# A change to a kernel

A Trainium2 kernel in Tile. Each change is traced through the code before it is run; then its result is given, and at the end why.

## The inputs

From the reference program:

~~~python
D_MODEL = 1024
BATCH = 1
SEQ = 512
DEPTH = 2
CHUNK = 64
QBLK = 128
POOL_WIDTH = D_MODEL
POOL_GROUPS = 4
POOL_GROUP = POOL_WIDTH // POOL_GROUPS
POOL_WINDOWS = (2, 4, 8, 16)
DIFF_QK_DIM = 128
DIFF_V_DIM = 2 * DIFF_QK_DIM
DIFF_HEADS = D_MODEL // DIFF_V_DIM
DIFF_QK_WIDTH = DIFF_HEADS * 2 * DIFF_QK_DIM
DIFF_V_WIDTH = DIFF_HEADS * DIFF_V_DIM
ROT_DIM = DIFF_QK_DIM // 4
ROPE_THETA = 500000.0
N_BRANCHES = 2
IN_WIDTH = POOL_WIDTH + 2 * DIFF_QK_WIDTH + DIFF_V_WIDTH + N_BRANCHES * D_MODEL
FFN_HIDDEN = -(-8 * D_MODEL // (3 * 256)) * 256
NORM_EPS = 1e-6
kernel_name = "hybrid_pool_diffattn_gated_block"
_drawn_inputs = setup_inputs
def setup_inputs(seed: int = 0) -> dict:
    key = jax.random.key(seed)
    ks = jax.random.split(key, 16)
    f32 = jnp.float32
    nrm = lambda k, shp, std: jax.random.normal(k, shp, f32) * std
    return {
        "x": jax.random.normal(ks[0], (BATCH, SEQ, D_MODEL), f32),
        "norm1_g": 1.0 + nrm(ks[1], (DEPTH, D_MODEL), 0.02),
        "w_in": nrm(ks[2], (DEPTH, D_MODEL, IN_WIDTH), D_MODEL ** -0.5),
        "q_norm_g": 1.0 + nrm(ks[3], (DEPTH, DIFF_QK_DIM), 0.02),
        "k_norm_g": 1.0 + nrm(ks[4], (DEPTH, DIFF_QK_DIM), 0.02),
        "lam_q1": nrm(ks[5], (DEPTH, DIFF_QK_DIM), 0.1),
        "lam_k1": nrm(ks[6], (DEPTH, DIFF_QK_DIM), 0.1),
        "lam_q2": nrm(ks[7], (DEPTH, DIFF_QK_DIM), 0.1),
        "lam_k2": nrm(ks[8], (DEPTH, DIFF_QK_DIM), 0.1),
        "subln_g": 1.0 + nrm(ks[9], (DEPTH, DIFF_V_DIM), 0.02),
        "pool_w": nrm(ks[10], (DEPTH, POOL_GROUPS, POOL_GROUP, POOL_GROUP), POOL_GROUP ** -0.5),
        "pool_scale": 1.0 + nrm(ks[11], (DEPTH, POOL_WIDTH), 0.02),
        "w_out": nrm(ks[12], (DEPTH, D_MODEL, D_MODEL), D_MODEL ** -0.5),
        "norm2_g": 1.0 + nrm(ks[13], (DEPTH, D_MODEL), 0.02),
        "w_ffn_in": nrm(ks[14], (DEPTH, D_MODEL, 2 * FFN_HIDDEN), D_MODEL ** -0.5),
        "w_ffn_out": nrm(ks[15], (DEPTH, FFN_HIDDEN, D_MODEL), FFN_HIDDEN ** -0.5),
    }
def setup_inputs(seed=0):
    import zlib
    import numpy as np
    out = dict(_drawn_inputs(seed))
    spreads = {}
    factors = {'q_norm_g': 6.743,
     'k_norm_g': 6.864,
     'lam_k2': 4.866,
     'subln_g': 5.255,
     'pool_scale': 4.975,
     'norm2_g': 3.154}
    for name, (base, spread) in spreads.items():
        noise = np.random.default_rng([zlib.crc32(name.encode()), seed]).standard_normal(out[name].shape)
        drawn = base * np.exp(spread * noise) if base else spread * noise
        out[name] = __import__('jax').numpy.asarray(drawn.astype(out[name].dtype))
    for name, factor in factors.items():
        out[name] = (out[name] * factor).astype(out[name].dtype)
    return out
~~~

## The kernel

This version passes the check below. Parts that the changes do not touch are left out, as marked.

~~~python
import heapq
import math
from contextlib import ExitStack
import concourse.bass as bass
import concourse.tile as tile
from concourse import mybir
from concourse.masks import make_identity
from concourse._compat import with_exitstack
F32 = mybir.dt.float32
F32R = mybir.dt.float32r
BF16 = mybir.dt.bfloat16
AF = mybir.ActivationFunctionType
ALU = mybir.AluOpType
AX = mybir.AxisListType
PSUM = bass.MemoryType.PSUM
P = 128
D = 1024
S = 512
L = 2
NT = S // P
KD = D // P
QK = 128
VD = 256
CHUNK = 64
ROT = 32
HALF = ROT // 2
THETA = 500000.0
FF = 2816
EPS = 1e-6
WINDOWS = (2, 4, 8, 16)
MASKED = -3.0e38
RAWS, SPLITS = 7, 6
WARM = 8
GROUPS = (0, 4, 8, 12, 16)
PRODUCTS = (1, 4, 5, 6, 2, 7, 3)
LOADS = {1: (0, 0), 4: (1, 4), 5: (1, 0), 2: (0, 4)}
UNITS = {(0, 2): [(-1, 0)], (0, 7): [(-1, 1)], (0, 3): [(-1, 2)], (1, 1): [(-1, 3)],
         (1, 7): [(0, 0)], (1, 3): [(0, 1)], (2, 1): [(0, 2)], (2, 4): [(0, 3)],
         (2, 7): [(1, 0)], (2, 3): [(1, 1)], (3, 1): [(1, 2)], (3, 4): [(1, 3)],
         (3, 7): [(2, 0)], (3, 3): [(2, 1)], (4, 1): [(2, 2)], (4, 7): [(2, 3)]}
ODD = 20
HIDDEN_AT = {ODD: ("m",), 0: ("mj", "u"), 4: ("pr", "m"), 8: ("mj", "u"), 12: ("pr", "m"), 16: ("mj", "u")}
R_QG, R_LAM = 0, 256
ORDER = (3, 2, 1, 0)
SCORE_WAIT, PROB_WAIT, AV_WAIT, NORM_WAIT, MERGE_WAIT = 33600, 25200, 11400, 15000, 15000
QK_AWAY, SCORE_AWAY, PROB_AWAY, AV_AWAY, MERGE_AWAY = 28000, 26000, 32000, 18000, 24000
NORMED, ROTATED, JOINED, GATED, SUMMED, GATE = 7200, 2400, 2400, 4800, 9600, 2400
HIDDEN_DELAYS = (26000, 28000), (8000, 14000)
def weight_plan():
    plan = []
    def block(name, layer, cols, k0=0, k1=KD):
        for k in range(k0, k1, 2):
            plan.append((name, layer, (k, k + 1), cols))
    def span(*parts):
        return [c for a, n in parts for c in range(a, a + n)]
    def qk(j):
        return span((1024 + 256 * j, 256), (2048 + 256 * j, 256))
    def vg(j):
        return span((3072 + 256 * j, 256), (5120 + 256 * j, 256))
    def ug(j):
        return span((256 * j, 256), (4096 + 256 * j, 256))
    def gate_up(f):
        return span((P * f, 256), (FF + P * f, 256))
    for layer in range(L):
        for i, j in enumerate(ORDER):
            block("w_in", layer, qk(j))
            if i >= 2:
                for cb in range(2):
                    k = 2 * ORDER[i - 2]
                    block("w_out", layer, span((512 * cb, 512)), k, k + 2)
            block("w_in", layer, vg(j))
            if i:
                block("w_in", layer, ug(ORDER[i - 1]))
        block("w_in", layer, ug(ORDER[3]))
        ks = [2 * j + a for j in ORDER[2:] for a in range(2)]
        for d in range(4):
            plan.append(("w_out", layer, ks, span((P * d, P), (P * (d + 4), P))))
        for k in range(4):
            plan.append(("w_ffn_in", layer, (k, k + 4), gate_up(ODD)))
        def out(f0, pairs):
            for i in pairs:
                plan.append(("w_ffn_out", layer, range(f0, f0 + 4), span((256 * i, 256))))
        def quarter(f0, side, k0, h):
            plan.append(("w_ffn_in", layer, (k0 + 2 * h, k0 + 2 * h + 1), gate_up(f0 + 2 * side)))
        for g, f0 in enumerate(GROUPS):
            for n in PRODUCTS:
                for h in range(2 if n in LOADS else 0):
                    quarter(f0, *LOADS[n], h)
                for source, i in UNITS.get((g, n), ()):
                    if source < 0:
                        if not i % 2:
                            block("w_ffn_out", layer, span((256 * i, 512)), ODD, ODD + 2)
                    else:
                        out(GROUPS[source], (i,))
        out(GROUPS[-2], range(4))
        out(GROUPS[-1], range(4))
    return plan
# ... lines 98 to 108 left out
):
    nc = tc.nc
    const = ctx.enter_context(tc.tile_pool(name="const", bufs=1))
    sb = ctx.enter_context(tc.tile_pool(name="sb", bufs=1))
    ps = ctx.enter_context(tc.tile_pool(name="ps", bufs=1, space=PSUM))
    hbm = ctx.enter_context(tc.tile_pool(name="hbm", bufs=1, space=bass.MemoryType.DRAM))
    def mm_ps():
        return ps.tile([P, 512], F32, name="mm", tag="mm", bufs=8)
    s_ps = tr_ps = mm_ps
    const.tile([P, 32], F32, name="pad")
    ident = const.tile([P, P], F32, name="ident")
    tab = const.tile([P, 2 * NT * ROT + 4 * 16], F32, name="tab")
    mhalf = const.tile([P, 4], F32, name="mhalf")
    scale = const.tile([P, 3 * L * KD + 4 * L], F32, name="scale")
    lam_tile = const.tile([P, 3 * L], F32, name="lam")
    neglam = [lam_tile[:, i:i + 1] for i in range(L)]
    l2s = [lam_tile[:, L + 2 * i:L + 2 * i + 2] for i in range(L)]
    cos_t = tab[:, :NT * ROT].rearrange("p (t r) -> p t r", t=NT)
    sin_t = tab[:, NT * ROT:2 * NT * ROT].rearrange("p (t r) -> p t r", t=NT)
    inv_t = tab[:, 2 * NT * ROT:].rearrange("p (j c) -> p j c", j=4)
    for tag, width, bufs in (("ss", 1, 4), ("r", 4, 4), ("ss4", 4, 4), ("st", 2, 4), ("mx", 2, 4), ("rc", 2, 4), ("sso", 1, 4),
                             ("head", 16, 2), ("stats", 24, 2)):
        sb.tile([P, width], F32, name=tag, tag=tag, bufs=bufs)
    sb.tile([P, 4, 4, ROT], F32, name="m12", tag="m12")
    halves = [sb.tile([P, 2, S], F32, name=f"res{i}", tag=f"res{i}") for i in range(KD // 2)]
    res = [halves[d // 2][:, d % 2, :] for d in range(KD)]
    lams = [sb.tile([P, 2, 2, QK], F32, name="lv", tag="up", bufs=2) for i in range(L)]
    sb.tile([P, 16 + S], F32, name="us", tag="us", bufs=2)
    def spread(row):
        return row.partition_broadcast(P)
    rotary, rms_rows = {}, {}
    def gain_column(layer, i):
        k = 3 * L * KD + 4 * layer + i
        return scale[:, k:k + 1]
    def head_gains(layer):
        g = sb.tile([P, 2, S], F32, name="hg", tag="hg")
        rms_rows[layer] = g[:, 1, :]
        cs, sn = rotary[layer] = [g[:, 0, i * VD:(i + 1) * VD].rearrange("p (a t r) -> p a t r", a=2, t=NT) for i in range(2)]
        row = sb.tile([P, 2, ROT], F32, name="gr", tag="m12")
        for a in range(2):
            nc.sync.dma_start(row[:, a, :], spread(rows[layer][R_QG + QK * a:R_QG + QK * a + ROT]))
        for a in range(2):
            def times(to, table, gains):
                nc.gpsimd.tensor_tensor(to, table, gains.unsqueeze(1).broadcast_to(list(table.shape)), op=ALU.mult)
# ... lines 153 to 158 left out
    def lambdas():
        for layer in range(L):
            lam_init = 0.8 - 0.6 * math.exp(-0.3 * layer)
            lv, nl = lams[layer], neglam[layer]
            lp = sb.tile([P, 2, QK], F32, name="lp", tag="qn", bufs=3)
            nc.vector.tensor_mul(lp, lv[:, :, 0, :], lv[:, :, 1, :])
            l2 = l2s[layer]
            nc.vector.tensor_reduce(l2, lp, axis=AX.X, op=ALU.add)
            nc.scalar.activation(l2, l2, AF.Exp)
            nc.vector.tensor_sub(nl, l2[:, 1:2], l2[:, 0:1])
            nc.vector.tensor_scalar_add(nl, nl, -lam_init)
    plan = weight_plan()
    at = [0]
    transfers = []
    def split(hi, lo, src):
        return nc.scalar.copy(hi, src), nc.vector.tensor_sub(lo, src, hi.bitcast(F32))
    def split_half(hi, lo, src):
        half = nc.scalar.activation(hi, src, AF.Copy, scale=0.5)
        return half, nc.vector.scalar_tensor_tensor(lo, src, 0.5, hi.bitcast(F32), op0=ALU.mult, op1=ALU.subtract)
    def loaded():
        i = at[0]
        at[0] += 1
        raw = sb.tile([P, 2, 512], F32, name="raw", tag="raw", bufs=RAWS)
        transfers.append(nc.sync.dma_start(raw.rearrange("p a b -> p (a b)"), wts[i]))
        return raw, i
    made = [None, None]
    def parts(raw, piece_no=None):
        hi = sb.tile([P, 2, 512], F32R, name="whi", tag="whi", bufs=SPLITS)
        lo = sb.tile([P, 2, 512], F32R, name="wlo", tag="wlo", bufs=SPLITS)
        if piece_no is None:
            made[:] = split(hi, lo, raw)
        else:
            nc.scalar.copy(hi, raw)
            made[0] = nc.scalar.activation(lo, raw, AF.Copy, scale=-1.0)
            nc.gpsimd.dma_start(lo.rearrange("p a b -> p (a b)"), wts[piece_no], accum_op=ALU.add)
        return hi, lo
    def rows_of(pair, n=2):
        hi, lo = (x.rearrange("p a b -> p (a b)").rearrange("p (k c) -> p k c", k=n) for x in pair)
        return [(hi[:, k, :], lo[:, k, :]) for k in range(n)]
    def piece(n=2, by_dma=False):
        raw, i = loaded()
        return rows_of(parts(raw, i if by_dma else None), n)
    def wblock(n):
        return [pair for _ in range(n // 2) for pair in piece()]
    clock = [0]
    waiting = []
    count = [0]
    running = [False]
    def later(delay, what):
        heapq.heappush(waiting, (clock[0] + delay, count[0], what))
        count[0] += 1
    def after(delay, what):
        if delay:
            later(delay, what)
        else:
            what()
    def run_due(done=None):
        if running[0]:
            return
        running[0] = True
        while waiting and (waiting[0][0] <= clock[0] if done is None else not done()):
            heapq.heappop(waiting)[2]()
        running[0] = False
        assert done is None or done()
    chain = [None]
    def chained():
        return tc.issue_after(chain[0].ins) if chain[0] is not None else ExitStack()
    def three(acc, a, b, start, stop):
        (ah, al), (bh, bl) = a, b
        check = dict(skip_group_check=True)
        nc.tensor.matmul(acc, lhsT=ah, rhs=bh, start=start, stop=False, **check)
        nc.tensor.matmul(acc, lhsT=ah, rhs=bl, start=False, stop=False, **check)
        last = nc.tensor.matmul(acc, lhsT=al, rhs=bh, start=False, stop=stop, **check)
        clock[0] += 3 * 512
        return last
    def in_turn(acc, pairs, start=True, stop=True):
        for i, (a, b) in enumerate(pairs):
            run_due()
            with chained() if not i else ExitStack():
                last = three(acc, a, b, start and not i, stop and i == len(pairs) - 1)
        chain[0] = last
    def product(acc, pairs):
        n = len(pairs)
        for i, ((ah, al), (bh, bl)) in enumerate(pairs):
            run_due()
            nc.tensor.matmul(acc, lhsT=ah, rhs=bh, start=i == 0, stop=False)
            nc.tensor.matmul(acc, lhsT=ah, rhs=bl, start=False, stop=False)
            last = nc.tensor.matmul(acc, lhsT=al, rhs=bh, start=False, stop=i == n - 1)
            clock[0] += 3 * acc.shape[-1]
        return last
    def transpose(dst, src):
        nc.tensor.transpose(dst, src, ident)
        clock[0] += 2 * P
    def turned(src, n, tag=None, bufs=1, near=None, wait=0):
        if near is None:
            near = sb.tile([P, n * P], F32, name="near", tag=tag, bufs=bufs)
        away = hbm.tile([P, n * P], F32, name="away", tag="away", bufs=8)
        nc.vector.transpose(near.rearrange("p (c k j) -> p k c j", c=4, k=n), src.rearrange("p (k c i) -> p k c i", k=n, c=4))
        nc.sync.dma_start(away, near)
        def back():
            for c in range(4):
                nc.sync.dma_start(
                    near[32 * c:32 * (c + 1), :].rearrange("i (q r) -> i q r", q=4),
                    away.rearrange("(q i) (c r) -> c i q r", q=4, c=4)[c])
        def back_behind():
            with tc.issue_after(transfers[-1].ins):
                back()
        if wait:
            later(wait, back_behind)
        else:
            back()
        return near.rearrange("p (q k j) -> p k q j", q=4, k=n)
    def squares_of(x):
        return x.rearrange("p k (q j) -> p k q j", q=4)
    def rsqrt_mean(ss, n, width, times=(1.0,), eps=None):
        r = sb.tile([P, width], F32, name="r", tag="r", bufs=4)
        part = width // len(times)
        for i, f in enumerate(times):
            cs = slice(i * part, (i + 1) * part)
            e = EPS / (f * f) if eps is None else eps[i]
            nc.vector.tensor_scalar(r[:, cs], ss[:, cs], 1.0 / (n * f * f), e, op0=ALU.mult, op1=ALU.add)
        nc.gpsimd.tensor_tensor(r, r, mhalf[:, :width], op=ALU.pow)
        return r
    def small(name, width=1):
        return sb.tile([P, width], F32, name=name, tag=name, bufs=4)
    ready = set()
    def need(*keys):
        run_due(lambda: all(k in ready for k in keys))
    def gain(i, k):
        return scale[:, L * KD + i * KD + k:L * KD + i * KD + k + 1]
    def new_xT():
        xh = sb.tile([P, KD, S], F32R, name="xh", tag="xh")
        xl = sb.tile([P, KD, S], F32R, name="xl", tag="xl")
        return xh, xl
    def pair(name, tag, n):
        return [sb.tile([P, n, S], F32R, name=name + part, tag=tag, bufs=2) for part in "hl"]
    def rotate(qn, t, layer):
        cs, sn = rotary[layer]
        both = sb.tile([P, 4, 4, ROT], F32, name="m12", tag="m12")
        def by(to, x, table):
            to, x = (v.rearrange("p (a h) r -> p a h r", a=2) for v in (to, x))
            nc.vector.tensor_mul(to, x, table.unsqueeze(2).broadcast_to(list(x.shape)))
        m1, m2 = both[:, 0], both[:, 1]
        by(m1, qn[:, :, :ROT], cs[:, :, t, :])
        for a in range(2):
            b = (1 - a) * HALF
            here = slice(a * HALF, (a + 1) * HALF)
            by(m2[:, :, here], qn[:, :, b:b + HALF], sn[:, :, t, here])
        nc.vector.tensor_add(qn[:, :, :ROT], m1, m2)
    def token(t):
        return slice(t * P, (t + 1) * P)
    nc.scalar.dma_start(scale, scales)
    cold = sb.tile([P, 512], BF16, name="cold", tag="mt", bufs=3)
    nc.vector.memset(cold, 0.0)
    loaded_table = sb.tile([P, 1], F32, name="table", tag="sso", bufs=4)
# ... lines 314 to 317 left out
    for _ in range(WARM):
        nc.tensor.matmul(warm, lhsT=cold[:, :P], rhs=cold, start=True, stop=True)
    xh, xl = new_xT()
    wraws = [sb.tile([P, 4, 512], F32, name="raw4", tag="qk", bufs=2) for _ in range(2)]
    first_acc = [tr_ps(), tr_ps(), s_ps(), s_ps()]
    squares = [None]
    ones = const.tile([P, 1], F32, name="ones")
    nc.vector.memset(ones, 1.0)
    stats = [None]
    folded = [None]
    def square_pair(src, n=2):
        sq = sb.tile([P, 2, S], F32, name="sq", tag="mj", bufs=2)
        if n == 1:
            nc.scalar.activation(sq, src[0], AF.Square)
        else:
            for a in range(2):
                nc.scalar.activation(sq[:, a, :], src[a], AF.Square)
        if squares[0] is None:
            squares[0] = sq
        else:
            nc.vector.tensor_add(squares[0], squares[0], sq)
    def token_stats(full, bank=mm_ps):
        st = sb.tile([P, 6, NT], F32, name="stats", tag="stats", bufs=2)
        stats[0] = st
        sq = sb.tile([P, S], F32, name="sq2", tag="ta", bufs=2)
        folded[0] = nc.vector.tensor_add(sq, squares[0][:, 0, :], squares[0][:, 1, :])
        squares[0] = None
        ss = bank()[:, :NT]
        for t in range(NT):
            nc.tensor.matmul(ss[:, t:t + 1], lhsT=sq[:, token(t)], rhs=ones, start=True, stop=True)
        nc.vector.tensor_scalar(st[:, 0, :], ss, 1.0 / D, EPS, op0=ALU.mult, op1=ALU.add)
        nc.gpsimd.tensor_tensor(st[:, 1, :], st[:, 0, :], mhalf, op=ALU.pow)
# ... lines 350 to 355 left out
    def first_step(i):
        xr = halves[i]
        wr = wraws[i // 2][:, i % 2 * 2:(i % 2 + 1) * 2, :]
        hi = sb.tile([P, 2, 512], F32R, name="whi", tag="whi", bufs=SPLITS)
        lo = sb.tile([P, 2, 512], F32R, name="wlo", tag="wlo", bufs=SPLITS)
        assert at[0] == i
        at[0] += 1
        for ks in (slice(0, 1), slice(1, 2)) if not i else (slice(0, 2),):
            for to, src in ((wr, wts), (xr, x_t)):
                nc.sync.dma_start(to[:, ks, :], src[i].rearrange("p (a s) -> p a s", a=2)[:, ks, :])
        for ks in ((slice(0, 1), slice(1, 2)) if not i else (slice(0, 2),)):
            with ExitStack() as behind:
                if ks.start:
                    behind.enter_context(tc.issue_after(made.ins))
                if i or ks.start:
                    split(hi[:, ks, :], lo[:, ks, :], wr[:, ks, :])
                else:
                    nc.scalar.copy(hi[:, 0, :], wr[:, 0, :])
# ... lines 374 to 386 left out
    def first_products(t, steps):
        for k, wh, wl in steps:
            ah, al = xh[:, k, token(t)], xl[:, k, token(t)]
            nc.tensor.matmul(first_acc[t], lhsT=ah, rhs=wh, start=not k, stop=False)
            nc.tensor.matmul(first_acc[t], lhsT=ah, rhs=wl, start=False, stop=False)
            nc.tensor.matmul(first_acc[t], lhsT=al, rhs=wh, start=False, stop=k == KD - 1)
            clock[0] += 3 * 512
    steps = [first_step(i) for i in range(KD // 2)]
    k, wh, wl = steps[0][0]
    for a, b in ((xh, wh), (xl, wh), (xh, wl)):
        for t in range(NT):
            nc.tensor.matmul(first_acc[t], lhsT=a[:, 0, token(t)], rhs=b, start=a is xh and b is wh, stop=False)
    clock[0] += 3 * NT * 512
    for step in steps[0][1:] + steps[1]:
        for t in range(NT):
            first_products(t, [step])
    nc.sync.dma_start(tab, tables)
    head_gains(0)
    def spread_rms(layer):
        row = tr_ps()
        for t in range(NT):
            transpose(row[:, token(t)], stats[0][:, 1, t:t + 1].broadcast_to([P, P]))
        nc.scalar.copy(rms_rows[layer], row)
    for layer in range(L):
        lam_init = 0.8 - 0.6 * math.exp(-0.3 * layer)
        if layer:
            head_gains(layer)
        later(81600, lambda layer=layer: spread_rms(layer))
        def x_tok(t):
            return [(xh[:, k, token(t)], xl[:, k, token(t)]) for k in range(KD)]
        def x_all(t0=0, t1=NT):
            return [(xh[:, k, t0 * P:t1 * P], xl[:, k, t0 * P:t1 * P]) for k in range(KD)]
        def cut(pairs, c0, c1):
            return [(h[:, c0:c1], l[:, c0:c1]) for h, l in pairs]
        def attention(j, before, then):
            if before is not None:
                need(*((layer, before, "s", t) for t in range(NT)))
            at_start = not layer and j == ORDER[0]
            roomy = layer and j == ORDER[0]
            norm_eps = {}
            qh, ql = pair("q", "qk", 4)
            mj = sb.tile([P, 2, S], F32, name="mj", tag="mj", bufs=2)
            def v_at(v, t):
                return v[:, t // 2, t % 2 * VD:(t % 2 + 1) * VD]
            def turn(t, qn):
                if at_start:
                    tp = tr_ps()
                    for h in range(4):
                        transpose(tp[:, h * P:(h + 1) * P], qn[:, h, :])
                    into, src = [x[:, :, token(t)] for x in (qh, ql)], tp.rearrange("p (h c) -> p h c", h=4)
                else:
                    into, src = [squares_of(x[:, :, token(t)]) for x in (qh, ql)], qn
                nc.scalar.activation(src[:, :2], src[:, :2], AF.Copy, scale=gain_column(layer, 0))
                split(*into, src)
                later(SCORE_WAIT if at_start else SCORE_AWAY, lambda: scores(t))
            def scores(t):
                width = (t + 1) * P
                pr = sb.tile([P, 2, S], F32, name="pr", tag="m" if at_start and t > 1 else "pr", bufs=2)
                prob = [pr[:, c, :width] for c in range(2)]
                st = small("st", 2)
                mx = small("mx", 2)
                for c in range(2):
                    sc = s_ps()
                    product(sc[:, :width], [(
                        (qh[:, c, token(t)], ql[:, c, token(t)]), (qh[:, 2 + c, :width], ql[:, 2 + c, :width]))])
                    nc.vector.memset(sc[:CHUNK, width - CHUNK:width], MASKED)
                    nc.vector.tensor_reduce(mx[:, c:c + 1], sc[:, :width], axis=AX.X, op=ALU.max, negate=True)
                    nc.scalar.activation(prob[c], sc[:, :width], AF.Exp, bias=mx[:, c:c + 1], accum_out=st[:, c:c + 1])
                norm_eps[j, t] = rc = small("rc", 2)
                def joined():
                    nc.vector.reciprocal(rc[:, 1:2], st[:, 1:2])
                    nc.vector.scalar_tensor_tensor(rc[:, 0:1], rc[:, 1:2], st[:, 0:1], neglam[layer], op0=ALU.mult, op1=ALU.mult)
                    nc.vector.scalar_tensor_tensor(prob[0], prob[1], rc[:, 0:1], prob[0], op0=ALU.mult, op1=ALU.add)
                    nc.scalar.activation(rc[:, 1:2], st[:, 0:1], AF.Square, scale=EPS ** 0.5 / (1.0 - lam_init))
                    if at_start:
                        later(PROB_WAIT + (4000 if t == NT - 1 else 0) - JOINED, lambda: turn_prob(t, prob[0]))
                    else:
                        near = turned(prob[0], t + 1, *(("ta", 2) if roomy else ()), near=None if roomy else prob[1])
                        later(PROB_AWAY - JOINED, lambda: turn_prob(t, near))
                    ready.add((layer, j, "s", t))
                after(JOINED, joined)
            def turn_prob(t, pr):
                if at_start:
                    tp = tr_ps()
                    for k in range(t + 1):
                        transpose(tp[:, token(k)], pr[:, token(k)])
                if at_start and t % 2:
                    ah, al = (sb.tile([P, S], F32R, name="a" + p, tag="u", bufs=2) for p in "hl")
                elif roomy and t % 2:
                    both = sb.tile([P, 2, S], F32R, name="a", tag="m", bufs=2)
                    ah, al = both[:, 0, :], both[:, 1, :]
                else:
                    ah, al = (sb.tile([P, S], F32R, name="a" + p, tag="a" + p) for p in "hl")
                width = (t + 1) * P
                if at_start:
                    split(ah[:, :width], al[:, :width], tp[:, :width])
                else:
                    split(*(squares_of(x[:, :width].rearrange("p (k c) -> p k c", c=P)) for x in (ah, al)), pr)
                later(AV_WAIT if at_start else AV_AWAY, lambda: weighted(t, ah, al))
            def weighted(t, ah, al):
                if (layer, j, "v", t) not in ready:
                    later(2400, lambda: weighted(t, ah, al))
                    return
                o = mm_ps()[:, :VD]
                product(o, [((ah[:, token(k)], al[:, token(k)]), (v_at(vh, k), v_at(vl, k))) for k in range(t + 1)])
                ss = small("sso")
                m = sb.tile([P, VD], F32, name="mt", tag="mt", bufs=3)
                nc.scalar.activation(m, o, AF.Square, accum_out=ss)
                r = rsqrt_mean(ss, VD, 1, (1.0 - lam_init,), [norm_eps[j, t][:, 1:2]])
                def gated():
                    nc.vector.scalar_tensor_tensor(m, o, r, tb[t // 2][:, t % 2, :], op0=ALU.mult, op1=ALU.mult)
                    ready.add((layer, j, "o", t))
                    if at_start:
                        later(MERGE_WAIT - GATED, lambda: turn_out(t, m))
                    else:
                        near = turned(m, 2, "mt", 3)
                        later(MERGE_AWAY - GATED, lambda: turn_out(t, near))
                after(GATED, gated)
            def turn_out(t, m):
                if at_start:
                    tp = tr_ps()
                    for a in range(2):
                        transpose(tp[:, a * P:(a + 1) * P], m[:, a * P:(a + 1) * P])
                    into, src = mj[:, :, token(t)], tp[:, :VD].rearrange("p (a c) -> p a c", a=2)
                else:
                    into, src = squares_of(mj[:, :, token(t)]), m
                for a in range(2):
                    nc.scalar.activation(into[:, a], src[:, a], AF.Copy, scale=gain_column(layer, 2 + a))
                ready.add((layer, j, "mj", t))
            if not at_start:
                w = wblock(KD)
            held = []
            def evicted(t, acc):
                qn = sb.tile([P, 4, QK], F32, name="qn", tag="qn", bufs=3)
                ss = small("ss4", 4)
                for h in range(4):
                    nc.scalar.activation(qn[:, h, :], acc[:, h * QK:(h + 1) * QK], AF.Square, accum_out=ss[:, h:h + 1])
                r = rsqrt_mean(ss, QK, 4, (QK ** -0.5, 1.0), [stats[0][:, i, t:t + 1] for i in (3, 4)])
                def normed():
                    for h in range(4):
                        nc.scalar.activation(qn[:, h, :], acc[:, h * QK:(h + 1) * QK], AF.Copy, scale=r[:, h:h + 1])
                    after(ROTATED, rotated)
                def rotated():
                    rotate(qn, t, layer)
                    tag = ("us", 2) if roomy and t % 2 else ("qn", 3)
                    near = qn if at_start else turned(qn.rearrange("p h c -> p (h c)"), 4, *tag)
                    later((17400 + 5700 * t if at_start else QK_AWAY) - NORMED - ROTATED, lambda: turn(t, near))
                after(NORMED, normed)
            for t in range(NT):
                if at_start:
                    acc = first_acc[t]
                    first_products(t, steps[2])
                    if t == 1:
                        token_stats(True)
                        evicted(*held.pop())
                    first_products(t, steps[3])
                    if not t:
                        held.append((t, acc))
                        continue
                else:
                    acc = mm_ps()
                    product(acc, list(zip(x_tok(t), w)))
                    if layer and j == ORDER[0] and t < 2:
                        held.append((t, acc))
                        if not t:
                            continue
                        token_stats(True, s_ps)
                        evicted(*held.pop(0))
                evicted(t, acc)
                if t == 1 and then is not None:
                    then()
            if before is not None:
                need(*((layer, before, "o", t) for t in range(NT)))
            vh, vl = pair("v", "v", 2)
            tb = [sb.tile([P, 2, VD], F32, name="tb", tag="tb", bufs=2) for _ in range(2)]
            with tc.issue_after(folded[0].ins) if at_start else ExitStack():
                w = wblock(KD)
            if at_start:
                with tc.issue_after(transfers[-1].ins):
                    for i in range(L):
                        nc.sync.dma_start(lams[i].rearrange("p a b c -> p (a b c)"), spread(rows[i][R_LAM:R_LAM + 4 * QK]))
            for t in range(NT):
                acc = mm_ps()
                product(acc, list(zip(x_tok(t), w)))
# ... lines 571 to 576 left out
                ready.add((layer, j, "v", t))
                if at_start and t == 1:
                    lambdas()
            return mj
        def pool_weights(j):
            raw = sb.tile([P, 2, VD], F32, name="pwr", tag="raw", bufs=RAWS)
            nc.scalar.dma_start(raw.rearrange("p a b -> p (a b)"), pool_w[layer, j])
            both = sb.tile([P, 2, 2, VD], F32R, name="pw", tag="pw")
            hi, lo = both[:, 0], both[:, 1]
            split(hi, lo, raw)
            return [(hi[:, a, :], lo[:, a, :]) for a in range(2)]
        def windowed(j, c, acc, uh, ul):
            window = WINDOWS[j]
            up = sb.tile([P, 16 + S], F32, name="up", tag="up", bufs=2)
# ... lines 591 to 593 left out
            while step < window:
                cur = sb.tile([P, 16 + S], F32, name="us", tag="us", bufs=2)
# ... lines 596 to 598 left out
            head = sb.tile([P, 16], F32, name="head", tag="head", bufs=2)
# ... lines 600 to 603 left out
            def rounded():
                split(uh[:, c, :], ul[:, c, :], prev[:, 16:])
                ready.add((layer, j, "u", c))
            after(SUMMED, rounded)
        def merged(j, mj, mh, ml):
# ... lines 609 to 616 left out
            for c in range(2):
                acc = mm_ps()
                product(acc, list(zip(cut(w, VD + c * P, VD + (c + 1) * P), x_all())))
                ta = sb.tile([P, S], F32, name="ta", tag="ta", bufs=2)
                nc.vector.tensor_mul(ta, acc, rms_rows[layer])
                gates.append(ta)
                def bent(c=c, ta=ta):
                    nc.scalar.activation(ta, ta, AF.Tanh, scale=0.5)
                    ready.add((layer, j, "g", c))
                after(GATE, bent)
            need(*((layer, j, "mj", t) for t in range(NT)), *((layer, j, x, c) for x in "ug" for c in range(2)))
            for c in range(2):
                y = mm_ps()
                product(y, list(zip(cut(pw, c * P, (c + 1) * P), [(uh[:, a, :], ul[:, a, :]) for a in range(2)])))
                ta = gates[c]
                k = KD * layer + 2 * j + c
                nc.vector.scalar_tensor_tensor(ta, ta, 1.0, y, op0=ALU.add, op1=ALU.mult)
                nc.vector.scalar_tensor_tensor(ta, ta, scale[:, k:k + 1], mj[:, c, :], op0=ALU.mult, op1=ALU.add)
                split_half(mh[:, c, :], ml[:, c, :], ta)
        def add_out(d, acc, cs=slice(0, S)):
            return nc.vector.tensor_add(res[d][:, cs], acc, res[d][:, cs])
        def cols(pairs, i):
            return cut(pairs, i * P, (i + 1) * P)
        class Sets:
            def __init__(self):
                self.xh, self.xl = new_xT()
                self.raw = []
                self.made = {}
            def put(self, i):
                g = [gain(2 * layer + 1, d) for d in (i, i + 4)]
                raw = sb.tile([P, 2, S], F32, name="xg", tag=("u", "pr")[i // 2], bufs=2)
                self.raw.append(raw)
                for a in range(2):
                    nc.scalar.activation(raw[:, a, :], res[i + 4 * a], AF.Copy, scale=g[a])
                hi, lo = ([x[:, i, :], x[:, i + 4, :]] for x in (self.xh, self.xl))
                for a in range(2):
                    split(hi[a], lo[a], raw[:, a, :])
                square_pair([res[i], res[i + 4]])
            def sums(self):
                t1 = [sb.tile([P, 4, VD], F32R, name="xt" + p, tag="v", bufs=2) for p in "hl"]
                two = [sb.tile([P, 2, 4, VD], F32R, name="xr" + p, tag="qk", bufs=2) for p in "hl"]
                left, right = slice(0, VD), slice(VD, S)
                for i, raw in enumerate(self.raw):
                    a, b = raw[:, 0, :], raw[:, 1, :]
                    nc.vector.tensor_sub(a[:, left], a[:, right], a[:, left])
                    split(t1[0][:, i, :], t1[1][:, i, :], a[:, left])
                for i, raw in enumerate(self.raw):
                    a, b = raw[:, 0, :], raw[:, 1, :]
                    nc.vector.tensor_sub(a[:, right], b[:, right], a[:, right])
                    nc.vector.tensor_sub(b[:, right], b[:, right], a[:, left])
                    split(two[0][:, 0, i, :], two[1][:, 0, i, :], b[:, right])
                    nc.vector.tensor_sub(b[:, left], b[:, left], b[:, right])
                self.made = {5: t1, 6: [x[:, 0] for x in two], 7: [x[:, 1] for x in two]}
            def third(self):
                for i, raw in enumerate(self.raw):
                    split(*(x[:, i, :] for x in self.made[7]), raw[:, 0, VD:])
            def fourth(self):
                for i, raw in enumerate(self.raw):
                    split(self.xh[:, i, VD:], self.xl[:, i, VD:], raw[:, 1, :VD])
            def of(self, n):
                if n in self.made:
                    return self.made[n]
                ks, cs = {1: (0, 0), 2: (4, 0), 3: (4, VD), 4: (0, VD)}[n]
                return [x[:, ks:ks + 4, cs:cs + VD] for x in (self.xh, self.xl)]
        def project_out(j):
            w = []
            for d in range(KD):
                if not d % 4:
                    w = piece()
                acc = mm_ps()
                product(acc, [(cols(w, d % 4)[a], (ms[j][0][:, a, :], ms[j][1][:, a, :])) for a in range(2)])
                add_out(d, acc)
        def last_out(x):
            for i in range(4):
# ... lines 691 to 694 left out
                if not i:
                    for a in range(2):
                        in_turn(accs[a], pairs[a][:2], stop=False)
                for a in range(2):
                    in_turn(accs[a], pairs[a][0 if i else 2:], i > 0)
# ... lines 700 to 702 left out
        class Hidden:
            def __init__(self, f0, tag):
                self.f0 = f0
                self.parts = [sb.tile([P, 2, 2, VD], F32R, name="f" + p, tag=tag, bufs=2) for p in "hl"]
                self.h = {}
                for i in range(2):
                    hidden[f0 + i] = [x[:, :, i, :] for x in self.parts]
            def put(self, half, t, gate, up):
                if half not in self.h:
                    self.h[half] = sb.tile([P, 2, 2, P], F32, name="h", tag="tb", bufs=2)
                h = self.h[half]
                n = 2 * half + t
                th = sb.tile([P, VD], F32, name="th", tag="mt", bufs=3)
# ... lines 716 to 719 left out
                if t:
                    back, done = HIDDEN_DELAYS[self.f0 >= GROUPS[-1] and self.f0 < ODD]
                    near = turned(h.rearrange("p i t c -> p (i t c)"), 4, ("up", "us")[half], 2, wait=back)
                    later(back + done, lambda: self.back(half, near))
            def back(self, half, near):
                with tc.issue_after(made[0].ins), tc.issue_after(made[1].ins):
                    split(*(squares_of(x[:, half].rearrange("p i c -> p (i c)").rearrange("p (k c) -> p k c", c=P))
                            for x in self.parts), near)
                ready.add((layer, self.f0, half))
        def odd_group(x):
            to = Hidden(ODD, *HIDDEN_AT[ODD])
            w = [piece(2, k % 2 > 0) for k in range(4)]
            accs = [mm_ps(), mm_ps(), tr_ps(), tr_ps()]
            for k in range(4):
                for t in range(NT):
                    in_turn(accs[t], [((x.xh[:, k + 4 * a, token(t)], x.xl[:, k + 4 * a, token(t)]), w[k][a])
                                      for a in range(2)], not k)
                if not k:
                    x.sums()
            x.fourth()
            token_stats(False)
            for t in range(NT):
                to.put(t // 2, t % 2, accs[t][:, :VD], accs[t][:, VD:])
        def out_unit(d, w, f0, n, end=False):
            need(*((layer, f, half) for f in range(f0, f0 + n, 2) for half in range(2)))
            spans = [slice(0, S)] if not end or d < KD - 1 else [slice(0, VD), slice(VD, S)]
            for cs in spans:
                acc = mm_ps()
                if len(spans) == 1:
                    into = acc.rearrange("p (a b) -> p a b", a=2)
                    moving = [hidden[f] for f in range(f0, f0 + n)]
                else:
                    acc = acc[:, :VD]
                    into = acc
                    moving = [[x[:, cs.start // VD, :] for x in hidden[f]] for f in range(f0, f0 + n)]
                in_turn(into, list(zip(w, moving)))
                add_out(d, acc, cs)
                if end:
                    nc.sync.dma_start(out[d][:, cs], res[d][:, cs])
        odd_piece = [None]
        def odd_units(i):
            if not i % 2:
                odd_piece[0] = piece()
            for a in range(2):
                out_unit(2 * i + a, cols(odd_piece[0], 2 * (i % 2) + a), ODD, 2)
        def pair_units(f0, i, end=False):
            w = piece(4)
            for a in range(2):
                out_unit(2 * i + a, cols(w, a), f0, 4, end)
        def group(g, x):
            f0 = GROUPS[g]
            to = [Hidden(f0 + 2 * i, HIDDEN_AT[f0][i]) for i in range(2)]
            sets, raws = {}, {}
            a, b, c = [s_ps() for _ in range(2)], None, [tr_ps() for _ in range(2)]
            def temp(tag, bufs=1):
                return sb.tile([P, 512], F32, name="c" + tag, tag=tag, bufs=bufs)
            def prepare(n):
# ... lines 777 to 783 left out
                for h in range(2):
# ... lines 785 to 788 left out
                    elif n == 6:
                        made_of = sb.tile([P, 2, 512], F32, name="s2", tag=("pw", "hg")[h])
# ... lines 791 to 798 left out
                    sets[n].append(parts(made_of))
            def multiply(n, to, start=True):
                xs = x.of(n)
                for h in range(2):
                    w = rows_of(sets[n][h])
                    for t in range(2):
                        in_turn(to[t], [(tuple(p[:, 2 * h + k, token(t)] for p in xs), w[k]) for k in range(2)],
                                start and not h)
            x1, x2, x4 = [None] * 2, [None] * 2, [None] * 2
            for n in PRODUCTS:
                prepare(n)
# ... lines 810 to 813 left out
                for t in range(2):
                    if n == 1:
                        x1[t] = temp("ta", 2)
                        nc.scalar.copy(x1[t], a[t])
                    elif n == 4:
                        x4[t] = temp(*(("qn", 3), ("m12",))[t])
                        nc.scalar.copy(x4[t], b[t])
                    elif n == 6:
                        x2[t] = temp("qn", 3)
                        nc.vector.tensor_add(x2[t], b[t], x1[t])
                    elif n == 2:
                        to[0].put(0, t, a[t][:, :VD], a[t][:, VD:])
                    elif n == 7:
                        nc.vector.tensor_add(x1[t], b[t], x1[t])
                        c22 = temp(("ah", "al")[t])
                        nc.vector.tensor_add(c22, c[t], x1[t])
                        to[1].put(1, t, c22[:, :VD], c22[:, VD:])
# ... lines 831 to 833 left out
                if n == 7:
                    for t in range(2):
                        nc.vector.tensor_add(x4[t], x4[t], x1[t])
                        to[1].put(0, t, x4[t][:, :VD], x4[t][:, VD:])
                if n == 5 and not g:
                    x.third()
                for source, i in UNITS.get((g, n), ()):
# ... lines 841 to 844 left out
        def next_x(i):
            nonlocal xh, xl
            if not i:
                xh, xl = new_xT()
            for d in (2 * i, 2 * i + 1):
                g = gain(2 * layer + 2, d)
                nc.scalar.activation(xh[:, d, :], res[d], AF.Copy, scale=g)
                nc.vector.scalar_tensor_tensor(xl[:, d, :], res[d], g, xh[:, d, :].bitcast(F32), op0=ALU.mult, op1=ALU.subtract)
            square_pair([res[2 * i], res[2 * i + 1]])
        ms, mjs = {}, {}
        def mix(i):
            j = ORDER[i]
            if i == 2:
                need(*((layer, ORDER[3], "s", t) for t in range(NT)))
                ms[j] = pair("m", "qk", 4)
            else:
                ms[j] = pair("m", "m", 2)
            merged(j, mjs[j], *ms[j])
# ... lines 863 to 876 left out
        for i in range(4):
            pair_units(GROUPS[-1], i, layer == L - 1)
            if layer < L - 1:
                next_x(i)
    assert at[0] == len(plan) and not waiting
def constants():
    import numpy as np
# ... lines 884 to 888 left out
    def by_token(a):
        return a.reshape(NT, P, ROT).transpose(1, 0, 2).reshape(P, NT * ROT)
# ... lines 891 to 895 left out
def kernel(**inputs):
# ... lines 897 to 920 left out
    args = [nc.dram_tensor(k, v.shape, mybir.dt.from_np(v.dtype), kind="ExternalInput").ap() for k, v in arrays.items()]
    args.append(nc.dram_tensor("out_0", (KD, P, S), F32, kind="ExternalOutput").ap())
# ... lines 923 to 927 left out
~~~

## The check

Each version is built for the chip and then run in the instruction-level simulator with its race detector on. The run must end, and the outputs must be finite and agree with the reference within bounds. A version can fail by a data race, a semaphore race, a deadlock, NaN or inf, wrong values, a read of memory that it has not written, or a refusal by the build. The simulator fills memory that was never written with NaN and refuses most reads of bytes that still belong to an earlier tile. Tile gives a tile its slot at its first write; tiles of one tag take their slots in the order in which the code first writes them, while other ready work may be reordered; a deadlock over slots is found when the kernel is built.

## Change 1, to the kernel above

~~~diff
--- before.py
+++ after.py
@@ -42,9 +42,10 @@
 HIDDEN_AT = {ODD: ("m",), 0: ("mj", "u"), 4: ("pr", "m"), 8: ("mj", "u"), 12: ("pr", "m"), 16: ("mj", "u")}
 R_QG, R_LAM = 0, 256
 ORDER = (3, 2, 1, 0)
-SCORE_WAIT, PROB_WAIT, AV_WAIT, NORM_WAIT, MERGE_WAIT = 33600, 25200, 11400, 15000, 15000
+SCORE_WAIT, PROB_WAIT, AV_WAIT = 33600, 25200, 11400
 QK_AWAY, SCORE_AWAY, PROB_AWAY, AV_AWAY, MERGE_AWAY = 28000, 26000, 32000, 18000, 24000
 NORMED, ROTATED, JOINED, GATED, SUMMED, GATE = 7200, 2400, 2400, 4800, 9600, 2400
+EARLY_BACK = 9600
 HIDDEN_DELAYS = (26000, 28000), (8000, 14000)
 def weight_plan():
     plan = []
@@ -249,7 +250,7 @@
     def transpose(dst, src):
         nc.tensor.transpose(dst, src, ident)
         clock[0] += 2 * P
-    def turned(src, n, tag=None, bufs=1, near=None, wait=0):
+    def turned(src, n, tag=None, bufs=1, near=None, wait=0, behind=True):
         if near is None:
             near = sb.tile([P, n * P], F32, name="near", tag=tag, bufs=bufs)
         away = hbm.tile([P, n * P], F32, name="away", tag="away", bufs=8)
@@ -264,7 +265,7 @@
             with tc.issue_after(transfers[-1].ins):
                 back()
         if wait:
-            later(wait, back_behind)
+            later(wait, back_behind if behind else back)
         else:
             back()
         return near.rearrange("p (q k j) -> p k q j", q=4, k=n)
@@ -429,7 +430,7 @@
             def v_at(v, t):
                 return v[:, t // 2, t % 2 * VD:(t % 2 + 1) * VD]
             def turn(t, qn):
-                if at_start:
+                if at_start and t < 2:
                     tp = tr_ps()
                     for h in range(4):
                         transpose(tp[:, h * P:(h + 1) * P], qn[:, h, :])
@@ -458,18 +459,12 @@
                     nc.vector.scalar_tensor_tensor(rc[:, 0:1], rc[:, 1:2], st[:, 0:1], neglam[layer], op0=ALU.mult, op1=ALU.mult)
                     nc.vector.scalar_tensor_tensor(prob[0], prob[1], rc[:, 0:1], prob[0], op0=ALU.mult, op1=ALU.add)
                     nc.scalar.activation(rc[:, 1:2], st[:, 0:1], AF.Square, scale=EPS ** 0.5 / (1.0 - lam_init))
-                    if at_start:
-                        later(PROB_WAIT + (4000 if t == NT - 1 else 0) - JOINED, lambda: turn_prob(t, prob[0]))
-                    else:
-                        near = turned(prob[0], t + 1, *(("ta", 2) if roomy else ()), near=None if roomy else prob[1])
-                        later(PROB_AWAY - JOINED, lambda: turn_prob(t, near))
+                    near = turned(prob[0], t + 1, *(("ta", 2) if roomy else ()), near=None if roomy else prob[1])
+                    wait = PROB_WAIT + (4000 if t == NT - 1 else 0) if at_start else PROB_AWAY
+                    later(wait - JOINED, lambda: turn_prob(t, near))
                     ready.add((layer, j, "s", t))
                 after(JOINED, joined)
             def turn_prob(t, pr):
-                if at_start:
-                    tp = tr_ps()
-                    for k in range(t + 1):
-                        transpose(tp[:, token(k)], pr[:, token(k)])
                 if at_start and t % 2:
                     ah, al = (sb.tile([P, S], F32R, name="a" + p, tag="u", bufs=2) for p in "hl")
                 elif roomy and t % 2:
@@ -478,10 +473,7 @@
                 else:
                     ah, al = (sb.tile([P, S], F32R, name="a" + p, tag="a" + p) for p in "hl")
                 width = (t + 1) * P
-                if at_start:
-                    split(ah[:, :width], al[:, :width], tp[:, :width])
-                else:
-                    split(*(squares_of(x[:, :width].rearrange("p (k c) -> p k c", c=P)) for x in (ah, al)), pr)
+                split(*(squares_of(x[:, :width].rearrange("p (k c) -> p k c", c=P)) for x in (ah, al)), pr)
                 later(AV_WAIT if at_start else AV_AWAY, lambda: weighted(t, ah, al))
             def weighted(t, ah, al):
                 if (layer, j, "v", t) not in ready:
@@ -496,20 +488,11 @@
                 def gated():
                     nc.vector.scalar_tensor_tensor(m, o, r, tb[t // 2][:, t % 2, :], op0=ALU.mult, op1=ALU.mult)
                     ready.add((layer, j, "o", t))
-                    if at_start:
-                        later(MERGE_WAIT - GATED, lambda: turn_out(t, m))
-                    else:
-                        near = turned(m, 2, "mt", 3)
-                        later(MERGE_AWAY - GATED, lambda: turn_out(t, near))
+                    near = turned(m, 2, "mt", 3, wait=EARLY_BACK * at_start, behind=False)
+                    later(MERGE_AWAY - GATED, lambda: turn_out(t, near))
                 after(GATED, gated)
             def turn_out(t, m):
-                if at_start:
-                    tp = tr_ps()
-                    for a in range(2):
-                        transpose(tp[:, a * P:(a + 1) * P], m[:, a * P:(a + 1) * P])
-                    into, src = mj[:, :, token(t)], tp[:, :VD].rearrange("p (a c) -> p a c", a=2)
-                else:
-                    into, src = squares_of(mj[:, :, token(t)]), m
+                into, src = squares_of(mj[:, :, token(t)]), m
                 for a in range(2):
                     nc.scalar.activation(into[:, a], src[:, a], AF.Copy, scale=gain_column(layer, 2 + a))
                 ready.add((layer, j, "mj", t))
@@ -528,8 +511,9 @@
                     after(ROTATED, rotated)
                 def rotated():
                     rotate(qn, t, layer)
-                    tag = ("us", 2) if roomy and t % 2 else ("qn", 3)
-                    near = qn if at_start else turned(qn.rearrange("p h c -> p (h c)"), 4, *tag)
+                    tag = ("us", 2) if at_start or roomy and t % 2 else ("qn", 3)
+                    plain = at_start and t < 2
+                    near = qn if plain else turned(qn.rearrange("p h c -> p (h c)"), 4, *tag, wait=EARLY_BACK * at_start, behind=False)
                     later((17400 + 5700 * t if at_start else QK_AWAY) - NORMED - ROTATED, lambda: turn(t, near))
                 after(NORMED, normed)
             for t in range(NT):
~~~

### Trace

1. Hunks in order.
 - Constants: `NORM_WAIT` and `MERGE_WAIT` go, `EARLY_BACK = 9600` comes.
 - `turned`: new parameter `behind=True`; a delayed return trip is `back_behind` or plain `back`.
 - `turn`: the TensorE branch now needs `at_start and t < 2`; for t = 2, 3 the source is an SBUF view written through `squares_of`.
 - `joined`: the first head also calls `turned(prob[0], t + 1, near=prob[1])`; delays are kept.
 - `turn_prob`: the PSUM transposes go; `split` reads the `near` view.
 - `gated`: `turned(m, 2, "mt", 3, wait=EARLY_BACK * at_start, behind=False)`, so `mt` (3 slots) holds both `m` and `near`.
 - `turn_out`: the PSUM branch goes.
 - `rotated`: t = 2, 3 of the first head take a `near` from `us` (2 slots), delayed by 9600.

2. Removed names. The printed uses of `MERGE_WAIT` are the removed line alone, and `NORM_WAIT` has no printed use. Lines left out cannot be checked for either name. `PROB_WAIT`, `SCORE_WAIT` and `AV_WAIT` are still defined.

3. Does `wait` get a sane value? `at_start = not layer and j == ORDER[0]` is a bool, so the product is 9600 or 0. With 0, `if wait:` fails and `back()` runs at once, as in the other heads before. Hidden's call keeps `behind=True`. The `roomy` value may be 0 or a bool, and is only tested for truth.

4. Can a consumer be written before its return trip? If it could, it would read the block-transposed data, giving wrong values. For `rotated` at clock c, `back` is pushed at c+9600. `turn` is pushed at c+17400+5700t−9600: c+19200 for t=2, c+24900 for t=3. For `gated`, `turn_out` is at c+24000−4800 = c+19200. The heap pops by time, and `need` also pops in heap order without looking at the clock. So each `back` is issued in code before its reader, and Tile orders the reader after those four DMAs because they write the same `near`. The store `near` to `away`, then `back` over `near`, is likewise a tracked read-then-write on SBUF and write-then-read on the DRAM tile. The Trainium skill says two DMAs on one queue are not ordered and that the completion wait is what orders them; the tracked dependencies through `away` and `near` supply that wait here. Dropping `issue_after` removes only a queue-order preference.

5. First-head clock, with evicted(0) at 0. evicted(1) is at 3072, evicted(2) at 9216, evicted(3) at 15360; `first_products` never calls `run_due`. The V products then step by 1536. normed(0) and normed(1) run at 15360, rotated(0) and rotated(1) at 18432, turn(0) near 27648, turn(1) near 32256. rotated(2) runs near 19968, its back near 29952, turn(2) near 39936. rotated(3) runs near 26112, its back near 36096, turn(3) near 52224. Scores follow 33600 later: about 61, 66, 74 and 86 thousand. So every key column up to `width` is written in code before scores(t) reads it.

6. `qn` has three slots and four tiles plus `lp`. qn0 and qn1 stay until turn(0) and turn(1). qn2 is now released by its DVE transpose into `us` and the end of that read, earlier than before. qn3 waits for any of these, none of which needs qn3. No cycle.

7. `us` slots: near2 and near3 take the two. They are [P, 512] against the declared `[P, 16 + S]` = 528, so no growth. They are freed by turn(2) and turn(3), coded by about 52224, while the V loop runs to 15360 + 4·12288 = 64512. The `us` tiles of `windowed` come after that for the first head's pool, since `merged` takes the finished attention. turn(2) needs only the return trip, `qh`/`ql` and `scale`. Nothing in it waits on a later `us` tile.

8. `mt` with three slots is the tightest place. Approximate code times: weighted(0) 100k, weighted(1) 104k, gated(0) 105k, gated(1) 109k, weighted(2) 111k, gated(2) 116k, turn_out(0) 124k, weighted(3) and turn_out(1) about 128k. First writes in order: m0 slot A, m1 B, near0 C. near1 needs A, freed when m0's transpose into near0 has read it. m2 needs B, freed by m1's transpose into near1. near2 then needs C or A, freed by turn_out(0) or turn_out(1), which come later in code.
 Does turn_out(0) depend on near2? It needs near0's four DMAs, `scale` and `mj`. `mj` competes in its tag with the square tiles, whose reader `folded` is already past. No edge leads back to near2, so other ready work passes it and frees C. m3 takes the next slot freed, by turn_out(1) or by near2's transpose; near3 likewise. Were weighted(1) to fall after gated(0), the order m0, near0, m1, near1 would put m2 on m1's slot, freed by its transpose into near1, or on near0's, freed by turn_out(0): no loop. `cold` was consumed by the warm matmuls. A delay, then, and not a deadlock.

9. `pr` in place. `prob[1]` is read by the merging `scalar_tensor_tensor`, then overwritten by the DVE transpose of `prob[0]`. Both are on SBUF tracked by Tile, and `st` has already been accumulated. Widths: `near` is `[P, width]` = (t+1)·128 and n = t+1, so the rearrange by c=4, k=n is exact. t=0 gives 128, t=3 gives 512. Tiles t = 2, 3 are in tag `m` with shape [P, 2, S], so `prob[1]` exists there too. All columns below `width` were written: `activation(prob[c], sc[:, :width])`, with the masked block set by memset. No NaN can come in.

10. Layout. The DVE transposes 32×32 blocks only, as the skill states; `turned` finishes the block exchange through DRAM. Its return view is `p k q j`, and `squares_of` gives the destination k, q, j over the same 128 columns. For t=2 of Q/K, n=4 against `qh[:, :, token(t)]` with 4 heads; for `m`, n=2 against `mj[:, :, token(t)]`. For `turn_prob`, `x[:, :width]` splits into k blocks of 128, then q=4. Shapes agree and the transpose is full, so the mixed sources in `qh` share one layout. The in-place gain on `src[:, :2]` writes SBUF, legal for ScalarE.

11. `away` is a tile of the DRAM pool, with `bufs=8`. At most two Q/K trips, immediate probability trips and up to four `m` trips overlap; a back needs no later `away`. PSUM use falls: the removed `tr_ps` calls only drop tiles of tag `mm`. `ident` is still used by `spread_rms` and turn(0), turn(1). The final `not waiting` holds since `need` on `"mj"` drains each back before its turn_out.

12. Weighing: no fault was found in the printed lines. The riskiest new access is near2 in `mt`, and then the delayed return trip. The first is closed by `into, src = squares_of(mj[:, :, token(t)]), m`, which frees near0 without needing near2; the second by `later(MERGE_AWAY - GATED, ...)` exceeding 9600. The remaining risk is an unseen use of a removed constant or a slot cycle in left-out code. The forecast is a pass.

Verdict before the run: it passes the check (chance of passing: 88 in 100).

### Result

The version deadlocked.

~~~text
DeadlockException: Deadlock detected!
Tile up_2328 (needed by I-2329, InstMemset from kernel.py::575) is waiting for a slot of tag 'up' (without tag= or offset=, a tile's tag is its name) of pool 'sb' (bufs=2); all of that tag's slots are held by up_1393, up_1465.
Tile us_1402 (needed by I-1403, InstMemset from kernel.py::580) is waiting for a slot of tag 'us' (without tag= or offset=, a tile's tag is its name) of pool 'sb' (bufs=2); all of that tag's slots are held by us_1396, us_1399.
Tile near_876 (needed by I-878, InstStreamTranspose from kernel.py::257) is waiting for a slot of tag 'mt' of pool 'sb' (bufs=3); all of that tag's slots are held by mt_830, mt_847, mt_866.
Tile whi_1308 (needed by I-1310, InstTensorCopy from kernel.py::175) is waiting for a slot of tag 'whi' (without tag= or offset=, a tile's tag is its name) of pool 'sb' (bufs=6); all of that tag's slots are held by whi_1032, whi_1038, whi_1044, whi_1050, whi_1296, whi_1302.
Tile raw_1807 (needed by I-1808, InstDMACopy from kernel.py::183) is waiting for a slot of tag 'raw' (without tag= or offset=, a tile's tag is its name) of pool 'sb' (bufs=7); all of that tag's slots are held by raw_1306, raw_1312, raw_1628, raw_1634, raw_1640, raw_1646, raw_1752.
If the tiles on a line above must be live at the same time, raise bufs= for their tag or give some of them another tag.
  line 907, in kernel: with tile.TileContext(nc) as tc:
~~~

## Trying a fix

The `mt` line of the message is the root: `near_876` waits while `mt_830`, `mt_847` and `mt_866`, three `m` tiles, hold all three slots. Step 8 put near0 third. But `need` on the "s" keys, coded near clock 66500, pops scores(2) and scores(3) without advancing the clock to their times of about 74000 and 86000. That pulls weighted(2) from 111000 to about 105000, level with gated(0), and the message shows three `m` tiles written first. Each `m` is freed only after its transpose into a `near`, and near0 needs such a slot. `turned(m, 2, "mt", 3, ...)` set this off. A repair can take the first head's `near` from another tag. `us` is wide enough, and its Q/K tenants end at turn(2) and turn(3). Other heads kept `mt` in the passing version.

~~~diff
--- before.py
+++ after.py
@@ -489,5 +489,6 @@
                     nc.vector.scalar_tensor_tensor(m, o, r, tb[t // 2][:, t % 2, :], op0=ALU.mult, op1=ALU.mult)
                     ready.add((layer, j, "o", t))
-                    near = turned(m, 2, "mt", 3, wait=EARLY_BACK * at_start, behind=False)
+                    tag = ("us", 2) if at_start else ("mt", 3)
+                    near = turned(m, 2, *tag, wait=EARLY_BACK * at_start, behind=False)
                     later(MERGE_AWAY - GATED, lambda: turn_out(t, near))
                 after(GATED, gated)
~~~

Three `m` tiles may now precede near0: its slot in `us` comes from turn(2), and its transpose frees m0. near2 and near3 wait for turn_out(0) and turn_out(1), which need neither `mt` nor a later `us` tile. A [P, 256] tile fits the 528-column slot, so space does not grow. The risks are the order against `windowed`, partly in left-out lines, and a later head whose order shifted with the clock by the removed transposes. A pass is likelier. Chance of passing: 82 in 100.

The patched version passed the check.

The run confirms the cause for the check: with the first head's `near` in `us`, the build's deadlock is gone and the values agree. It shows neither the exact clocks nor a chip's behaviour, for the patched version was not run on one. The patch cures the fault for the check and keeps the whole change. The other heads still put `m` and `near` in `mt`, guarded by their spacing alone.

## Why change 1 failed

A slot comes free only after its tile's last reader, and tiles of one tag are first written in code order; the second is one of the check's rules. So tiles whose last reader makes the first write of another tile of their own tag must not be able to fill that tag. Before the change the first head's `m` was read by TensorE into PSUM, tag `mm`, and its release never asked for a second `mt` slot.

On a chip. The build stops while the instructions are being ordered, so no program exists and nothing reaches a chip.

The trace in hindsight. Step 8 went wrong. It set "gated(0) 105k, gated(1) 109k, weighted(2) 111k" and cleared only orders with near0 ahead of m2. The spacing came from step 5's "about 61, 66, 74 and 86 thousand", treated as clock times. Step 4 had itself noted that `need` pops "without looking at the clock", but step 8 did not apply this: in that drain the clock grows for scores 2 and 3 only by their products, 2304 and 3072, and every later delay counts from there.

Independently of times, three `mt` slots with an `m` that needs another `mt` slot to be released called for testing the order m0, m1, m2, near0. Step 12 ranked this tag riskiest but closed it with `turn_out`, which frees a `near` and never an `m`. The patched version leaves that `m` order possible and makes it harmless.

To carry over. When a reader that a tile's release waits for is made to write a new tile of the same tag, test the order in which all of that tag's slots fill with sources first, with delays counted from the clock as it stands when `need` drains the queue.
